# A change to a kernel

A Trainium2 kernel in raw Bass. Each change is traced through the code before it is run; then its result is given, and at the end why.

## The inputs

From the reference program:

~~~python
D_MODEL = 2048
BATCH = 1
SEQ = 256
DEPTH = 2
N_MIXERS = 2
PLE_DIM = 256
CONV_K = 31
FFN_CONV_K = 3
D_FF = 5632
DIFF_HEAD_DIM = 128
DIFF_HEADS = D_MODEL // (2 * DIFF_HEAD_DIM)
Q_BLOCK = 128
N_CONV_LAYERS = (DEPTH + 1) // 2
N_ATTN_LAYERS = DEPTH // 2
RMS_EPS = 1e-6
LN_EPS = 1e-5
MASK_VALUE = -1e30
kernel_name = "hybrid_conformer_conv_diff_attn_convffn"
_drawn_inputs = setup_inputs
def setup_inputs(seed: int = 0) -> dict:
    key = jax.random.key(seed)
    ks = jax.random.split(key, 32)
    D, F, dh = D_MODEL, D_FF, DIFF_HEAD_DIM
    na, nb = N_CONV_LAYERS, N_ATTN_LAYERS
    nrm = lambda k, shape, s: jax.random.normal(k, shape, jnp.float32) * s
    gain = lambda k, shape: 1.0 + 0.05 * jax.random.normal(k, shape, jnp.float32)
    return {
        "x": nrm(ks[0], (BATCH, SEQ, D), 1.0),
        "p": nrm(ks[1], (DEPTH, BATCH, SEQ, PLE_DIM), 1.0),
        "pre_mix_g": gain(ks[2], (DEPTH, D)),
        "post_mix_g": gain(ks[3], (DEPTH, D)),
        "conv_w_pw1": nrm(ks[4], (na, D, 2 * D), D ** -0.5),
        "conv_b_pw1": nrm(ks[5], (na, 2 * D), 0.02),
        "conv_w_dw": nrm(ks[6], (na, CONV_K, D), CONV_K ** -0.5),
        "conv_b_dw": nrm(ks[7], (na, D), 0.02),
        "conv_ln_g": gain(ks[8], (na, D)),
        "conv_ln_b": nrm(ks[9], (na, D), 0.02),
        "conv_w_pw2": nrm(ks[10], (na, D, D), D ** -0.5),
        "conv_b_pw2": nrm(ks[11], (na, D), 0.02),
        "attn_w_qkv": nrm(ks[12], (nb, D, 3 * D), D ** -0.5),
        "attn_lambda_q1": nrm(ks[13], (nb, dh), 0.1),
        "attn_lambda_k1": nrm(ks[14], (nb, dh), 0.1),
        "attn_lambda_q2": nrm(ks[15], (nb, dh), 0.1),
        "attn_lambda_k2": nrm(ks[16], (nb, dh), 0.1),
        "attn_subln_g": gain(ks[17], (nb, 2 * dh)),
        "attn_w_o": nrm(ks[18], (nb, D, D), D ** -0.5),
        "pre_ffn_g": gain(ks[19], (DEPTH, D)),
        "post_ffn_g": gain(ks[20], (DEPTH, D)),
        "ffn_w_in": nrm(ks[21], (DEPTH, D, 2 * F), D ** -0.5),
        "ffn_w_dw": nrm(ks[22], (DEPTH, FFN_CONV_K, 2 * F), FFN_CONV_K ** -0.5),
        "ffn_w_out": nrm(ks[23], (DEPTH, F, D), F ** -0.5),
        "ple_pre_g": gain(ks[24], (DEPTH, D)),
        "ple_w_gate": nrm(ks[25], (DEPTH, D, D), D ** -0.5),
        "ple_b_gate": nrm(ks[26], (DEPTH, D), 0.02),
        "ple_w_proj": nrm(ks[27], (DEPTH, PLE_DIM, D), PLE_DIM ** -0.5),
        "ple_post_g": gain(ks[28], (DEPTH, D)),
    }
def setup_inputs(seed=0):
    import zlib
    import numpy as np
    out = dict(_drawn_inputs(seed))
    spreads = {}
    factors = {'attn_lambda_q1': 64.0,
     'attn_lambda_k1': 54.752,
     'attn_subln_g': 2.691,
     'ple_pre_g': 4.48,
     'ple_b_gate': 24.143,
     'attn_lambda_q2': 6.281,
     'attn_lambda_k2': 6.853}
    for name, (base, spread) in spreads.items():
        noise = np.random.default_rng([zlib.crc32(name.encode()), seed]).standard_normal(out[name].shape)
        drawn = base * np.exp(spread * noise) if base else spread * noise
        out[name] = __import__('jax').numpy.asarray(drawn.astype(out[name].dtype))
    for name, factor in factors.items():
        out[name] = (out[name] * factor).astype(out[name].dtype)
    return out
~~~

## The kernel

This version passes the check below. Parts that the changes do not touch are left out, as marked.

~~~python
import math
from contextlib import ExitStack
import concourse.bass as bass
from concourse import mybir
F32 = mybir.dt.float32
F32R = mybir.dt.float32r
ALU = mybir.AluOpType
ACT = mybir.ActivationFunctionType
AX_X = mybir.AxisListType.X
P = 128
RING = 4
UNIT_KT = 2
# ... lines 13 to 17 left out
class Tally:
# ... lines 19 to 23 left out
    def value(self):
        return self.n if self.loop is None else self.loop[0] * self.loop[1] + self.n
# ... lines 26 to 31 left out
def plus(i, per, k):
    return k if i is None else i * per + k
def trunk(nc, t, out):
# ... lines 35 to 43 left out
    KT = D // P
# ... lines 45 to 47 left out
    UPC = KT // UNIT_KT
# ... lines 49 to 61 left out
    place, UNITS = {}, 0
    for name, units in (("pw2", NC * UPC),
# ... lines 64 to 66 left out
        place[name] = UNITS
# ... lines 68 to 70 left out
    for name in place:
        stage = name.rstrip("01")
        if name == "pw2" or stage in ("down", "gate", "proj", "gates", "v", "wo"):
# ... lines 74 to 76 left out
    ADD = {"mix0": 0, "ffn0": 1, "ple0": 2, "mix1": 3, "ffn1": 4, "ple1": 5}
    LEFT = {"ln": 0, "ffn0": 1, "ple0": 2, "mix1": 3, "attn": 4, "ffn1": 5, "ple1": 6}
    HNORM = {"mix0": 0, "ffn0": 1, "ple0": 2, "mix1": 3, "ffn1": 4, "ple1": 5}
# ... lines 80 to 185 left out
    with ctx:
        def sem(name):
            return ctx.enter_context(nc.semaphore(name))
        ps = ctx.enter_context(nc.psum_tensor("ps", [P, 8, UNIT_N], F32))
# ... lines 190 to 194 left out
        units_used = sem("units_used")
# ... lines 196 to 254 left out
        biased = sem("biased")
# ... lines 256 to 312 left out
        def _(sp):
# ... lines 314 to 317 left out
            def token_stage(name, w, units, chunks_per_loop=1):
                wv = w.rearrange("(k p) n -> p k n", p=P)
                with sp.Fori(0, w.shape[1] // (UNIT_N * chunks_per_loop)) as i:
                    for n in range(chunks_per_loop * units):
                        cc, j = divmod(n, units)
                        u = place[name] + n
                        columns = bass.ds(i * (chunks_per_loop * UNIT_N) + cc * UNIT_N, UNIT_N)
                        load(i, chunks_per_loop * units, u,
                             [(raw[:, u % RING, q], wv[:, UNIT_KT * j + q, columns]) for q in range(UNIT_KT)])
# ... lines 327 to 355 left out
            for units, c in (((), 0), ((0,), 1), ((1, 2), 2), ((3, 4), 3), (range(5, CH_GLU * UPC), None)):
                for u in units:
                    load_glu(u)
                if c is not None:
# ... lines 360 to 370 left out
            for layer in range(DEPTH):
                if layer == 1:
                    feature_stage("qk", t["attn_w_qkv"][0], 3, CH_QK)
                    token_stage("v", t["attn_w_qkv"][0, :, 2 * D:3 * D], UPC)
                    token_stage("wo", t["attn_w_o"][0], UPC)
                feature_stage(f"up{layer}", t["ffn_w_in"][layer], 2, CH_FFN)
                token_stage(f"down{layer}", t["ffn_w_out"][layer], FUPC, 2)
# ... lines 378 to 382 left out
                token_stage(f"gates{layer}", t["ple_w_gate"][layer][:, UNIT_N:], UPC)
# ... lines 384 to 449 left out
        def _(act):
            act.sem_inc(stats_done, 1)
            act.sem_inc(hstats_done, 1)
            def split(i, per, first, n):
                for u in range(first, first + n):
                    act.wait_ge(landed[u % RING], plus(i, 32 * per // RING, 32 * (u // RING + 1)))
                    act.wait_ge(units_used, plus(i, per, slot_free(u)))
                    nc.scalar.copy(w_hi[:, u % RING], raw[:, u % RING]).then_inc(hi_split, 1)
            def chunk(i, per, first, post, tail=0, done=0):
                n = UPC - max(tail, 1)
                split(i, per, first + RING + done, n - done)
# ... lines 461 to 464 left out
            def h_squares(norm, add=None, pieces=range(PIECES)):
                for n in pieces:
                    c, half, columns = piece(n)
                    if add is None:
# ... lines 469 to 489 left out
                split(None, 0, first + RING, 2)
                h_squares(left, add, range(PIECES // 2, PIECES))
                split(None, 0, first + RING + 2, 2)
            def keep_rstd(n, bank=6):
                act.wait_ge(spread, n)
                nc.scalar.copy(rstd_all[:], ps[:, bank, 0:T]).then_inc(rstd_all_ready, 1)
            def keep_columns(some):
                for g in some:
                    _, rows, of, first = groups[g]
                    act.wait_ge(cols_turned, g + 1 if g < 2 else len(groups))
                    dst = {"cols": cols, "conv": wconv}[of]
                    bank, at = column_bank(g)
                    nc.scalar.copy(dst[:, first:first + rows], ps[:, bank, at:at + rows]).then_inc(cols_ready, 1)
            keep_columns(range(1))
            h_squares("mix0", pieces=range(PIECES - HALVES))
            keep_columns(range(1, 2))
            h_squares("mix0", pieces=range(PIECES - HALVES, PIECES))
            keep_rstd(1, 4)
            keep_columns(range(2, len(groups)))
            act.wait_ge(cols_ready, len(groups))
            def gate_of(p):
                c, q = divmod(p, 2)
                if c:
                    wait_pair(act, p)
                    act.wait_ge(glu_done, p - 1)
                    source = ps[:, 4 * (c % 2) + 2 + q, 0:T]
                else:
                    act.wait_ge(glu_scaled, p + 1)
                    source = glu[:, 2 + q]
                nc.scalar.activation(glu_gate[:, q], source, ACT.Sigmoid, bias=col("conv_b_pw1", KT + p)).then_inc(gates_ready, 1)
            def square(p):
                if p < 2:
                    act.wait_ge(v_shifted, 1)
                else:
                    act.wait_ge(v_done, p + 1)
                nc.scalar.activation(vq[:, p, 1], vq[:, p, 0], ACT.Square).then_inc(squared, 1)
            def first_taps(p):
                act.wait_ge(glu_done, p + 1)
                if p >= 2:
                    act.wait_ge(v_done, p - 1)
                for n in range(2 * ACT_PAIRS):
                    k, a = divmod(n, 2)
                    if n == 1 and p >= 2:
                        continue
                    if p and k and a == 0:
                        act.wait_ge(products_added, (ACT_PAIRS - 1) * (p - 1) + (k - 1 or ACT_PAIRS - 1))
                    ins = nc.scalar.activation(acc2[:, p % 2, a] if k == 0 else products[:, k - 1, a], u_ext[:, p, n:n + T],
                                               ACT.Identity if n == 0 else ACT.Copy, scale=wconv[:, n * KT + p:n * KT + p + 1],
                                               bias=col("conv_b_dw", p) if n == 0 else 0.0)
                    if k and a == 1:
                        ins.then_inc(products_made, 1)
                        if p == PAIRS - 1 and k == 2:
                            square(p - 1)
                    if k == 0 and a == (p < 2):
                        ins.then_inc(accs_begun, 1)
            for p in range(PAIRS):
                gate_of(p)
                first_taps(p)
                if p == 2:
                    square(0)
                    square(1)
                    for n in range(PE_TAPS):
                        nc.scalar.activation(tap_diag[:, n], ident[:], ACT.Copy,
                                             scale=wconv[:, (CK - PE_TAPS + n) * KT + PAIRS - 1:(CK - PE_TAPS + n) * KT + PAIRS]).then_inc(diags_made, 1)
                if p == 1:
                    act.wait_ge(shift_made, 1)
                    nc.scalar.copy(nshift[:], ps[:, 0, 0:T]).then_inc(shift_ready, 1)
                if 3 <= p < PAIRS - 1:
                    square(p - 1)
                if p == PAIRS - 3:
                    act.wait_ge(glu_used, CH_GLU * UPC - 2 * UPC + 6)
                    split(None, 0, 0, 1)
            square(PAIRS - 1)
            nc.scalar.activation(h_sink[:, 0:1], glu_gate[:, 0, 0:1], ACT.Silu).then_inc(silu_loaded, 1)
            act.wait_ge(glu_used, CH_GLU * UPC)
            split(None, 0, 1, RING - 1)
            for g in range(KT // 2):
                act.wait_ge(scaled, g + 1)
                for kt in range(2 * g, 2 * g + 2):
                    nc.scalar.activation(vq[:, kt, 0], vq[:, kt, 0], ACT.Silu, bias=col("conv_ln_b", kt),
# ... lines 570 to 575 stand in the diff
                    def made(half):
                        if biases:
                            act.wait_ge(biased, c * HALVES + (half + 1))
                        else:
                            wait_chunk(act, name, c, half, plus(i, UPC, used(end)))
                    y_squares(c * HALVES + PIECES * ADD[add], lambda half: ps[:, c * HALVES + half], c, made)
                peeled = int(done > 0)
                if done:
# ... lines 584 to 590 stand in the diff
                    keep_rstd(4)
                    def qk_chunk(i, c, s, last):
                        per, first = 2 * UPC, place["qk"] + UPC * (c if i is None else s)
                        split(i, per, first + 2 * RING, RING)
                        act.wait_ge(units_used, plus(i, per, used(first + UPC)))
                        nc.scalar.copy(qk[:, c], ps[:, 4 * s:4 * s + 4, T:2 * T]).then_inc(low_copied, 1)
                        if not last:
                            split(i, per, first + UPC + RING, RING)
                    with act.Fori(0, CH_QK // 2 - 1) as i:
                        for s in range(2):
                            qk_chunk(i, i * 2 + s, s, False)
                    act.wait_ge(lam_sums, 2)
                    nc.scalar.activation(lam[:, 2:4], lam[:, 0:2], ACT.Exp).then_inc(lam_exps, 1)
                    qk_chunk(None, CH_QK - 2, 0, False)
                    qk_chunk(None, CH_QK - 1, 1, True)
                    def exponentials(b):
                        n = P * (b % 2 + 1)
                        act.wait_ge(max_ready, b + 1)
                        if b:
                            act.wait_ge(wts_ready, b)
                        for m in range(2):
                            ins = nc.scalar.activation(probs[:, m, 0:n], score[:, b % 2, m, 0:n], ACT.Exp,
                                                       bias=nmax[:, b % 2, m:m + 1], accum_out=esum[:, b % 2, m:m + 1])
                        ins.then_inc(exp_done, 1)
                    def copy_weights(b):
                        act.wait_ge(wts_turned, b + 1)
                        blocks = slice(0, 1) if b % 2 == 0 else slice(1, 3)
                        nc.scalar.copy(w_t[:, b // 2, blocks],
                                       ps[:, 6, 0:P * (b % 2 + 1)].rearrange("p (k q) -> p k q", q=P)).then_inc(w_t_ready, 1)
                    def copy_v(c):
                        act.wait_ge(units_used, used(place["v"] + UPC * (c + 1)))
                        for half in range(HALVES):
                            ins = nc.scalar.activation(v_sb[:, half, UNIT_N * c:UNIT_N * (c + 1)],
                                                       ps[:, 2 * (c % 2) + half], ACT.Copy, scale=rstd[:, half:half + 1])
                        ins.then_inc(v_ready, 1)
                    def o_squares(b):
                        act.wait_ge(o_copied, b + 1)
                        if b:
                            act.wait_ge(ostats_done, b)
                        nc.scalar.activation(h_sink[:, 0:2 * DH], hn[:, b % 2, 2 * DH * (b // 2):2 * DH * (b // 2 + 1)], ACT.Square,
                                             accum_out=ostat[:, b // 2, b % 2:b % 2 + 1]).then_inc(ostats_done, 1)
                    head_gain = lambda kt: lam[:, 6 + kt % 2:7 + kt % 2]
                    for a in range(STEPS):
                        if a in V_COPY:
                            copy_v(V_COPY[a])
                        split(None, 0, place["v"] + RING + V_POS[a] - V_NEW[a], V_NEW[a])
                        if a >= 2:
                            copy_weights(a - 2)
                        if a < BLOCKS:
                            exponentials(a)
                        if a > PV_LAG:
                            o_squares(a - PV_LAG - 1)
                    o_squares(BLOCKS - BPC - 1)
                    split(None, 0, place["v"] + RING + V_POS[-1], NC * UPC - V_POS[-1])
                    copy_v(NC - 1)
                    x_high("attn", head_gain, range(0, 4))
                    for b in range(BLOCKS - BPC, BLOCKS):
                        o_squares(b)
                    x_high("attn", head_gain, range(4, 12))
                    split(None, 0, place["wo"] + RING, 2)
                    x_high("attn", head_gain, range(12, KT))
                    token_stage("wo", "mix1", done=2)
                new_h(f"mix{layer}", f"ffn{layer}", lambda kt: col("pre_ffn_g", layer * KT + kt), place[f"up{layer}"])
                act.wait_ge(p_turned, layer + 1)
                nc.scalar.copy(p_x[:, :, 0], tiles[:, 14:16]).then_inc(p_hi, 1)
                keep_rstd((3, 5)[layer])
                def up_chunk(i, c, s):
                    per, first = 2 * UPC, place[f"up{layer}"] + UPC * s
                    def ahead(k):
                        split(i, per, first + UPC + RING + k, 1)
                    split(i, per, first + 2 * RING, RING)
                    act.wait_ge(units_used, plus(i, per, used(first + UPC)))
                    act.wait_ge(mid_ready, c + (layer * CH_FFN + 1))
                    nc.scalar.copy(ext[:, :, FK - 1:], ps[:, 4 * s:4 * s + 4, T:2 * T]).then_inc(low_copied, 1)
                    ahead(0)
                    act.wait_ge(set_free, c + (sets_before[f"up{layer}"] + 3))
                    for f in range(4):
                        ins = nc.scalar.activation(acc[:, f], ext[:, f, 0:T], ACT.Copy,
                                                   scale=col(f"ffn_tap{layer}0", c * 2 + (f if f < 2 else FT + f - 2)))
                    ins.then_inc(first_tap, 1)
# ... lines 671 to 680 left out
                def down_chunk(i, c, cc, last):
                    per, first = 2 * FUPC, place[f"down{layer}"] + FUPC * (c if i is None else cc)
# ... lines 683 to 704 left out
                def gate(i, c, tail=0):
# ... lines 706 to 708 left out
                    chunk(i, UPC, place[f"gates{layer}"] + (0 if i is not None else UPC * (c - 1)), post, tail)
# ... lines 710 to 722 left out
        def _(dve):
# ... lines 724 to 728 left out
            def split(i, per, first, n):
                for u in range(first, first + n):
                    dve.wait_ge(hi_split, plus(i, per, u + 1))
                    dve.wait_ge(units_used, plus(i, per, slot_free(u)))
                    nc.vector.tensor_tensor(w_lo[:, u % RING], raw[:, u % RING], w_hi[:, u % RING].bitcast(F32),
                                            ALU.subtract).then_inc(split_done, 1)
            def chunk(i, first, post, last=False, done=0):
                split(i, UPC, first + RING + done, UPC - 1 - done)
# ... lines 737 to 783 left out
            def add_bias(c, made, product, dst, scale=None):
                for half in range(HALVES):
                    made(half)
                    rows = bias[:, bass.ds(c * UNIT_N, UNIT_N)]
                    if scale is None:
# ... lines 789 to 801 left out
            dve.wait_ge(hstats_done, PIECES * (HNORM["mix0"] + 1) + 1)
# ... lines 803 to 833 left out
            def convolve(p, taps):
# ... lines 835 to 839 left out
                for n, tap in enumerate(taps):
                    a = n % 2
                    if made[a] is not None:
# ... lines 843 to 850 left out
                    if (n + 1) % each == 0 and 1 <= k < ACT_PAIRS - 1:
                        dve.wait_ge(products_made, (ACT_PAIRS - 1) * p + k + 1)
                        if k > 1:
                            dve.wait_ge(products_added, (ACT_PAIRS - 1) * p + k - 1)
                        nc.vector.tensor_tensor(sums, sums, products[:, k], ALU.add).then_inc(products_added, 1)
                dve.wait_ge(dve_step, step.value())
                dve.wait_ge(products_added, (ACT_PAIRS - 1) * p + ACT_PAIRS - 2)
            def join(p):
                both = acc2[:, p % 2]
                nc.vector.tensor_tensor(both, both, products[:, 0], ALU.add).then_inc(products_added, 1)
                dve.wait_ge(products_added, (ACT_PAIRS - 1) * (p + 1))
                if p == PAIRS - 1:
                    dve.wait_ge(pe_taps, 1)
                    step.mark(nc.vector.tensor_tensor(both[:, 0], ps[:, 6, 0:T], both[:, 0], ALU.add))
                    dve.wait_ge(dve_step, step.value())
                nc.vector.tensor_tensor(vq[:, p, 0], both[:, 0], both[:, 1], ALU.add).then_inc(v_done, 1)
            for p in range(PAIRS):
                if p == 1:
                    unscaled(1)
                gated(p)
                if p:
                    join(p - 1)
                if p == 2:
                    dve.wait_ge(shift_ready, 1)
                    dve.wait_ge(v_done, 2)
                    nc.vector.tensor_tensor(vq[:, 0:2, 0], vq[:, 0:2, 0], nshift[:].unsqueeze(1).to_broadcast([P, 2, T]),
                                            ALU.add).then_inc(v_shifted, 1)
                if 3 <= p < PAIRS - 1:
                    add_up(p - 2)
                taps = list(range(2 * ACT_PAIRS, CK - (PE_TAPS if p == PAIRS - 1 else 0)))
                convolve(p, taps if p < 2 else taps[0:1] + [1] + taps[1:])
                if p == PAIRS - 3:
                    split(None, 0, 0, 1)
            join(PAIRS - 1)
            mean = ps[:, 2, 0:T].unsqueeze(1).to_broadcast([P, 2, T])
            scale = ps[:, 7, 0:T].unsqueeze(1).to_broadcast([P, 2, T])
            def center(groups_of_two):
                for g in groups_of_two:
                    part = vq[:, 2 * g:2 * g + 2, 0]
                    nc.vector.tensor_tensor(part, part, mean, ALU.subtract).then_inc(centered, 1)
            def scale_up(g):
                dve.wait_ge(centered, g + 1)
                part = vq[:, 2 * g:2 * g + 2, 0]
                nc.vector.tensor_tensor(part, part, scale, ALU.mult).then_inc(scaled, 1)
            def low_of(g):
                tiles_of = slice(2 * g, 2 * g + 2)
                dve.wait_ge(x_hi, KT * LEFT["ln"] + 2 * (g + 1))
                nc.vector.tensor_tensor(x[:, tiles_of, 1], vq[:, tiles_of, 0], x[:, tiles_of, 0].bitcast(F32),
                                        ALU.subtract).then_inc(x_ready, 2)
            dve.wait_ge(mean_made, 1)
            center(range(1))
            dve.wait_ge(moments, 1)
            stats[0] += 1
            step.mark(nc.vector.tensor_copy(ssum[:], ps[:, 0:2, 0:1].rearrange("p a b -> p (a b)")))
            dve.wait_ge(dve_step, step.value())
            step.mark(nc.vector.tensor_tensor(ssum[:], ssum[:], ssum[:], ALU.mult))
            dve.wait_ge(dve_step, step.value())
            nc.vector.scalar_tensor_tensor(meansq[:], ps[:, 3:5, 0:1].rearrange("p a b -> p (a b)"), LN_EPS, ssum[:],
                                           ALU.add, ALU.subtract).then_inc(var_ready, 1)
            center(range(1, 3))
            dve.wait_ge(rstd_ready, stats[0])
            diagonals(lambda half: rstd[:, half:half + 1])
            center(range(3, 5))
            dve.wait_ge(spread, 2)
            scale_up(0)
            center(range(5, 6))
            scale_up(1)
            center(range(6, 7))
            low_of(0)
            split(None, 0, 1, 1)
            center(range(7, 8))
            scale_up(2)
            low_of(1)
            scale_up(3)
            split(None, 0, 2, 1)
            low_of(2)
            scale_up(4)
            scale_up(5)
            low_of(3)
            split(None, 0, 3, 1)
# ... lines 931 to 938 stand in the diff
                    dve.wait_ge(bias_landed, 16)
                def post(i, c):
                    bank = lambda half: ps[:, c * HALVES + half]
                    if biases:
                        end = place[name] + UPC * (1 if i is not None else c + 1)
                        add_bias(c, lambda half: wait_chunk(dve, name, c, half, plus(i, UPC, used(end))), bank, bank)
                    times_gain(c * HALVES + PIECES * ADD[add], c, bank, i is None and c == NC - 1)
                if done:
                    chunk(None, place[name], lambda: post(None, 0), done=done)
                peeled = int(done > 0)
                with dve.Fori(0, NC - 1 - peeled) as i:
                    step.enter(i, HALVES)
# ... lines 951 to 957 stand in the diff
                    new_h(z_pieces, "mix1", lambda kt: col("pre_mix_g", KT + kt), place["qk"])
                    rstd_diagonals()
                    def qk_chunk(i, c, s, last):
                        per, first = 2 * UPC, place["qk"] + UPC * (c if i is None else s)
                        split(i, per, first + 2 * RING, RING)
                        dve.wait_ge(low_copied, c + (sets_before["qk"] + 1))
                        step.mark(nc.vector.tensor_tensor(qk[:, c], ps[:, 4 * s:4 * s + 4, 0:T], qk[:, c], ALU.add))
                        if not last:
                            split(i, per, first + UPC + RING, 1)
                        dve.wait_ge(dve_step, step.value())
                        nc.vector.tensor_tensor(qk[:, c], qk[:, c], rstd_tiles, ALU.mult).then_inc(set_free, 1)
                        if not last:
                            split(i, per, first + UPC + RING + 1, RING - 1)
                    dve.wait_ge(rstd_all_ready, 3)
                    with dve.Fori(0, CH_QK // 2 - 1) as i:
                        step.enter(i, 2)
                        for s in range(2):
                            qk_chunk(i, i * 2 + s, s, False)
                        step.leave(CH_QK // 2 - 1)
                    dve.wait_ge(lam_landed, 64)
                    for k in range(2):
                        nc.vector.tensor_tensor_reduce(lam_rows[:, 2 * k], lam_rows[:, 2 * k], lam_rows[:, 2 * k + 1], 1.0, 0.0,
                                                       ALU.mult, ALU.add, lam[:, k:k + 1]).then_inc(lam_sums, 1)
                    qk_chunk(None, CH_QK - 2, 0, False)
                    dve.wait_ge(lam_exps, 1)
                    step.mark(nc.vector.tensor_tensor(lam[:, 4:5], lam[:, 3:4], lam[:, 2:3], ALU.subtract))
                    dve.wait_ge(dve_step, step.value())
                    step.mark(nc.vector.tensor_scalar(lam[:, 5:6], lam[:, 4:5], -LAMBDA_INIT, None, ALU.add))
                    qk_chunk(None, CH_QK - 1, 1, True)
                    def maxima(a):
                        b, n = a % 2, P * (a % 2 + 1)
                        dve.wait_ge(scores_ready, a + 1)
                        shown = mask[:, T - n:T].unsqueeze(1).to_broadcast([P, 2, n])
                        step.mark(nc.vector.scalar_tensor_tensor(
                            score[:, b, :, 0:n], ps[:, 4 + a % 2].rearrange("p (m k) -> p m k", k=T)[:, :, 0:n], SCALE, shown,
                            ALU.mult, ALU.add))
                        dve.wait_ge(dve_step, step.value())
                        step.mark(nc.vector.tensor_reduce(nmax[:, b], score[:, b, :, 0:n], AX_X, ALU.max))
                        dve.wait_ge(dve_step, step.value())
                        nc.vector.tensor_scalar(nmax[:, b], nmax[:, b], -1.0, None, ALU.mult).then_inc(max_ready, 1)
                    def weights(a):
                        b, n = a % 2, P * (a % 2 + 1)
                        dve.wait_ge(exp_done, a + 1)
                        step.mark(nc.vector.reciprocal(coef[:, b], esum[:, b]))
                        dve.wait_ge(dve_step, step.value())
                        step.mark(nc.vector.tensor_scalar(coef[:, b, 1:2], coef[:, b, 1:2], lam[:, 5:6], None, ALU.mult))
                        if a >= 2:
                            dve.wait_ge(wts_turned, a - 1)
                        step.mark(nc.vector.tensor_scalar(wts[:, b, 0:n], probs[:, 0, 0:n], coef[:, b, 0:1], None, ALU.mult))
                        dve.wait_ge(dve_step, step.value())
                        nc.vector.scalar_tensor_tensor(wts[:, b, 0:n], probs[:, 1, 0:n], coef[:, b, 1:2], wts[:, b, 0:n],
                                                       ALU.mult, ALU.add).then_inc(wts_ready, 1)
                    dve.wait_ge(pool_consts, 8)
                    def copy_o(b):
                        dve.wait_ge(pv_done, b + 1)
                        bank = 7 if b < BLOCKS - BPC else 7 - b % BPC
                        nc.vector.tensor_copy(hn[:, b % 2, 2 * DH * (b // 2):2 * DH * (b // 2 + 1)], ps[:, bank, 0:2 * DH]).then_inc(o_copied, 1)
                    def head_means(c):
                        dve.wait_ge(ostats_done, BPC * (c + 1))
                        mine = slice(HALVES * c, HALVES * (c + 1))
                        stats[0] += 1
                        nc.vector.tensor_scalar(omean[:, mine], ostat[:, mine], 1.0 / (2 * DH), RMS_EPS, ALU.mult, ALU.add).then_inc(var_ready, 1)
                    def head_norm(c):
                        dve.wait_ge(rstd_ready, stats[0])
                        dve.wait_ge(o_copied, BPC * (c + 1))
                        for half in range(HALVES):
                            part = hn[:, half, UNIT_N * c:UNIT_N * (c + 1)].rearrange("p (a e) -> p a e", e=2 * DH)
                            nc.vector.tensor_tensor(part, part, orstd[:, 2 * c:2 * c + 2, half].unsqueeze(2).to_broadcast([P, 2, 2 * DH]),
                                                    ALU.mult).then_inc(hn_ready, 1)
                    head_gain = lambda kt: lam[:, 6 + kt % 2:7 + kt % 2]
                    for a in range(STEPS):
                        if a > PV_LAG:
                            copy_o(a - PV_LAG - 1)
                        if 1 <= a <= BLOCKS:
                            weights(a - 1)
                        split(None, 0, place["v"] + RING + V_POS[a] - V_NEW[a], V_NEW[a])
                        if a < BLOCKS:
                            maxima(a)
                        c, k = divmod(a - PV_LAG - 1, BPC)
                        if c >= 1 and k == 0:
# ... lines 1038 to 1053 left out
                    token_stage("wo", "mix1", done=2)
# ... lines 1055 to 1097 left out
                def down_chunk(i, c, cc, last):
                    per, first = 2 * FUPC, place[f"down{layer}"] + FUPC * (c if i is None else cc)
# ... lines 1100 to 1112 left out
                def gate_post(i, c):
                    def made(half):
                        if i is None and not c:
                            wait_chunk(dve, f"gate{layer}", 0, half, used(place[f"gate{layer}"] + UPC))
                        else:
                            end = place[f"gates{layer}"] + UPC * (c if i is None else 1)
                            wait_chunk(dve, f"gates{layer}", c - 1, half, plus(i, UPC, used(end)))
                    if i is not None or c:
# ... lines 1121 to 1123 left out
                    dve.wait_ge(proj_ready, NC * layer + (NC if i is not None or c else 1))
# ... lines 1125 to 1128 left out
                    times_gain(c * HALVES + PIECES * ADD[f"ple{layer}"], c,
                               lambda half: z[:, half, bass.ds(c * UNIT_N, UNIT_N)], i is None and c == NC - 1)
# ... lines 1131 to 1149 left out
        def _(pe):
# ... lines 1151 to 1175 left out
            def feature_chunk(i, per, name, s, c, left, n, between=None):
# ... lines 1177 to 1190 left out
                if i is None and n == 0:
# ... lines 1192 to 1195 left out
                for j in range(UPC):
                    if i is None and n == 0:
                        pe.wait_ge(x_ready, KT * LEFT[left] + max(2 * j + 2, KT // 2))
                    product(j, (2, 3) if j < early else (0, 1, 2, 3)).then_inc(units_used, 1)
                    if between is not None:
# ... lines 1201 to 1218 left out
            def token_chunk(i, first, bank, left=None, between=lambda j: None, start_with=4):
                for j in range(UPC):
                    u = first + j
                    if left is not None:
# ... lines 1223 to 1226 left out
            def token_stage(name, left, start_with=4):
                with pe.Fori(0, NC) as i:
                    token_chunk(i, place[name], lambda half: ps[:, i * HALVES + half], left, start_with=start_with)
# ... lines 1230 to 1333 left out
            token_stage("pw2", "ln", 2)
# ... lines 1335 to 1459 left out
~~~

## The check

Each version is built for the chip and then run in the instruction-level simulator with its race detector on. The run must end, and the outputs must be finite and agree with the reference within bounds. A version can fail by a data race, a semaphore race, a deadlock, NaN or inf, wrong values, a read of memory that it has not written, or a refusal by the build. The simulator fills memory that was never written with NaN and refuses most reads of bytes that still belong to an earlier tile.

## Change 1, to the kernel above

~~~diff
--- before.py
+++ after.py
@@ -570,6 +570,8 @@
                                          scale=col("conv_ln_g", kt)).then_inc(silu_ln, 1)
                 act.wait_ge(silu_ln, 2 * g + 2)
                 nc.scalar.copy(x[:, 2 * g:2 * g + 2, 0], vq[:, 2 * g:2 * g + 2, 0]).then_inc(x_hi, 2)
+                if g in (3, 5):
+                    split(None, 0, RING + g // 2 - 1, 1)
             def token_stage(name, add, biases=False, done=0):
                 def post(i, c):
                     end = place[name] + UPC * (c + 1 if i is None else 1 + peeled)
@@ -584,7 +586,7 @@
                     chunk(None, 0, place[name], lambda: post(None, 0), done=done)
                 with act.Fori(0, NC - peeled) as i:
                     chunk(i, UPC, place[name] + UPC * peeled, lambda: post(i, i + 1 if peeled else i))
-            token_stage("pw2", "mix0", biases=True)
+            token_stage("pw2", "mix0", biases=True, done=2)
             for layer in range(DEPTH):
                 if layer == 1:
                     new_h("ple0", "mix1", lambda kt: col("pre_mix_g", KT + kt), place["qk"])
@@ -931,8 +933,11 @@
             scale_up(6)
             low_of(4)
             scale_up(7)
-            for g in range(5, KT // 2):
-                low_of(g)
+            split(None, 0, RING, 1)
+            low_of(5)
+            low_of(6)
+            split(None, 0, RING + 1, 1)
+            low_of(7)
             def token_stage(name, add, biases=False, done=0):
                 dve.wait_ge(gain_landed, 16 * (ADD[add] + 1))
                 if biases:
@@ -951,7 +956,7 @@
                     chunk(i, place[name] + UPC * peeled, lambda: post(i, i + 1 if peeled else i))
                     step.leave(NC - 1 - peeled)
                 chunk(None, place[name] + UPC * (NC - 1), lambda: post(None, NC - 1), True)
-            token_stage("pw2", "mix0", biases=True)
+            token_stage("pw2", "mix0", biases=True, done=2)
             z_pieces = lambda c, half: z[:, half, UNIT_N * c:UNIT_N * (c + 1)]
             for layer in range(DEPTH):
                 if layer == 1:
~~~

### Trace

1. Hunks in order.
 - ACT, LayerNorm loop: after `x_hi` of groups 3 and 5 it adds `split(None, 0, RING + g // 2 - 1, 1)`. This touches `raw`, `w_hi`, `landed`, `units_used` and `hi_split`.
 - ACT: `token_stage("pw2", "mix0", biases=True, done=2)`. This alters split ranges, peels chunk 0 and touches `biased` and `ps`.
 - DVE, after `scale_up(7)`: `split(None, 0, RING, 1)`, `low_of(5)`, `low_of(6)`, `split(None, 0, RING + 1, 1)`, `low_of(7)`. This touches `w_lo`, `split_done` and `x`.
 - DVE: the same `done=2` for pw2. This alters split ranges, the loop trips and the PSUM waits of `post`.

2. Numbers. KT = 16, `UNIT_KT = 2`, so UPC = 8. pw2 covers `NC * UPC` units. Bank indices `c * HALVES + half` fill 8 banks, so NC = 4 and HALVES = 2. pw2 is the first entry of `place`, so its place is 0 and its units are 0..31: chunk c owns units 8c..8c+7 and banks 2c and 2c+1. RING is 4.

3. Which units do the added ACT splits take? At g = 3, `g // 2 - 1` is 0, so unit 4. At g = 5 it is 1, so unit 5. Units 0..3 were split before. The order 4, 5 matches the `hi_split` counts 5 and 6 that DVE waits for through `u + 1`. Each unit is split once.

4. Can the early ACT splits deadlock? Unit 4 takes slot 0, which PE frees by using unit 0. That needs early x tiles: `low_of(0)` for 2 tiles, and even a demand for 8 tiles would need only `low_of(3)`. `low_of(3)` needs `x_hi` of group 3, which ACT increments before its split at g = 3. DVE's scale_ups up to 5 stand before `low_of(3)` and need centering and the `spread` wait before `scale_up(0)`. Unit 5 needs unit 1 used, under the same conditions. The raw refill of slots 0 and 1 follows DVE's splits of units 0 and 1, both issued before `low_of(2)`. The printed waits make no cycle.

5. Can DVE block ACT? DVE's split of unit 4 waits for `hi_split` 5, given at ACT's g = 3. `low_of(5)` needs group 5's `x_hi`, which precedes ACT's second split. `low_of(6)` needs ACT's g = 6, which comes after split 5, and split 5 needs unit 1 used. Unit 1 depends on nothing after `low_of(3)`. DVE's split of unit 5 then finds `hi_split` 6. This closes.

6. ACT's pw2 stage. Peeled `chunk(None, 0, 0, ..., done=2)`: n = 7, and the split starts at 0 + 4 + 2 = 6 for 5 units, 6..10. The tail lines of `chunk` are left out; before the change the same helper covered 4..10 and the rest. The loop has `NC - 1` = 3 trips: first = 8, so units 12..18 at i = 0 and 28..34 at i = 2. The ranges continue exactly. Its post waits `biased` for `c * HALVES + (half + 1)` with c = i + 1: values 3 and 4 at i = 0, 7 and 8 at i = 2. That is the order in which DVE serves chunks 1..3. This side is consistent; its non-bias branch even uses `end` with `1 + peeled`.

7. DVE's pw2 stage: the ranges. Peeled chunk 0: `split(i, UPC, first + RING + done, UPC - 1 - done)` gives 6..10. The loop runs `NC - 1 - peeled` = 2 trips with first = 8: units 12..18, then 20..26. The last chunk has first = 24. The trip count passed to `step.leave` is also 2, with HALVES marks per trip as before. The ranges hold.

8. DVE's pw2 stage: the PSUM wait. The lines are `end = place[name] + UPC * (1 if i is not None else c + 1)` and `wait_chunk(dve, name, c, half, plus(i, UPC, used(end)))`. Does the value match the chunk once c is i + 1?
 - Peeled: c = 0, end = 8: chunk 0 complete. Right.
 - i = 0, c = 1: end = 8, value used(8) + 0. Chunk 1 owns units 8..15 and completes only at used(16). One chunk short.
 - i = 1, c = 2: value used(8) + 8 = used(16), while chunk 2 needs used(24). Short again.
 - Last: i is None, c = 3, end = 32. Right.
 Before the change c was i, so `1` was correct. "wo" also uses `done=2`, but without `biases`, so it never evaluates this line.

9. Does something else order DVE behind PE? The preceding splits at i = 0 end with unit 18 in slot 2, whose last user is unit 14. Freeing it means units 8..14 are used, so about 15 units are used. Unit 15, the last of chunk 1, is not covered; it writes banks 2 and 3. The split waits therefore bring DVE close but leave the final accumulation open. `hi_split` from ACT carries only the same slot knowledge. ACT's squares wait for `biased`, which DVE itself produces, so they add no order.

10. Could `wait_chunk` cover it by its `c` and `half`? Its body is left out. It takes the units value as an argument, and ACT's version and `gate_post` both compute that value for the exact chunk. If it uses another signal for half 0, half 1 still appears to rest on the value. On the printed lines the wait is stale for at least one half.

11. What is touched? `add_bias` gets `bank` as both product and destination, so DVE reads and writes banks 2 and 3 while PE may still be accumulating unit 15 there. The Trainium skill's PSUM page says TensorE writing and VectorE accessing one bank and quadrant at once is a collision and is not arbitrated. The same pair of accesses is also unordered on the same bytes: a bias could be added before unit 15's product is summed.

12. Weighing. The early splits close on printed waits, and the ranges are continuous. The stale `end` in DVE's biased post, for c = 1 and c = 2, leaves its accesses unordered against the last unit of the chunk whatever the timing, so the race detector should meet it before values are compared. Wrong values would be the secondary effect. The forecast is a data race on PSUM between PE and DVE in pw2; the only reserve is the unprinted body of `wait_chunk`.

Verdict before the run: it fails with a data race (chance of passing: 6 in 100).

### Result

The version failed with a data race.

~~~text
PsumBankConflict: PSUM bank conflict (core 0): DVE READ(ps) and the earlier PE WRITE(ps) both use PSUM bank 3, partitions 0-31, and nothing orders them: the earlier instruction is PE instruction #798 and engine DVE is only synchronized with PE instructions through #792.
Prior Instruction I-9897 :  PE Matmult out=[dt.float32@ps_set:R[PE_tmp_9778][[4096, 128], [1, 512]]] in=[dt.float32r@w_hi_52_set+3584:[[4096, 128], [1, 512]], dt.float32r@x_50_set+8064:[[8192, 128], [1, 128]]] start_tensor_calc=False stop_tensor_calc=True tile_size=(128, 128) tile_position=(0, 0)  update:S[units_used]++1
Current Instruction I-6445 : DVE TensorTensor out=[dt.float32@ps_set:R[DVE_tmp_6452][[4096, 128], [1, 512]]] in=[dt.float32@ps_set:R[DVE_tmp_6452][[4096, 128], [1, 512]], dt.float32@bias_102_set:R[DVE_tmp_6440][[2048, 128], [1, 512]]] op=AluOpType.add  update:S[biased]++1
~~~

## Trying a fix

Step 8 found this: the biased `post` on DVE keeps `1` in `end` although c is now i + 1. The message fits it: bank 3 is chunk 1, half 1, and the DVE READ carrying `biased` is synchronized with PE through #792, short of the closing Matmult #798. The count must gain `peeled`.

~~~diff
--- before.py
+++ after.py
@@ -946,5 +946,5 @@
                     bank = lambda half: ps[:, c * HALVES + half]
                     if biases:
-                        end = place[name] + UPC * (1 if i is not None else c + 1)
+                        end = place[name] + UPC * (1 + int(done > 0) if i is not None else c + 1)
                         add_bias(c, lambda half: wait_chunk(dve, name, c, half, plus(i, UPC, used(end))), bank, bank)
                     times_gain(c * HALVES + PIECES * ADD[add], c, bank, i is None and c == NC - 1)
~~~

With `done=2`, `end` becomes 16 in the loop, so the waits for half 1 of chunks 1 and 2 rest on used(16) and used(24). The peeled and last chunks keep 8 and 32, and ACT already uses the same sum. PE reaches these counts from splits that precede `post`, apart from the tail units, which the left-out part of `chunk` likely serves as in "wo". The remaining risk is a second fault in the early splits or in left-out bodies. Chance of passing: 88 in 100.

The patched version passed the check.

The run confirms that the longer wait removes the race and that the early splits end without a deadlock in the simulator; the patched version was not run on a chip. The patch cures the fault and gives up no part of the change: DVE now waits for the chunk that it reads. ACT's `end` already had the term, so no other printed place needs mending. What the forecast says of the tail units is a guess at left-out lines of `chunk`.

## Why change 1 failed

A VectorE access to a PSUM bank and quadrant must be ordered against the TensorE writes there; to read the finished sum, it must come after the chunk's last matmul into that bank. The rule comes from the message and from the Trainium skill's PSUM page, which wants TensorE writes and VectorE accesses to one bank and quadrant kept apart. Before the change, `done` was 0 in pw2, so trip and chunk agreed. The hardware does not arbitrate, so a chip could report an error and hold wrong data; that was not run.

The trace in hindsight. The forecast was right. Step 8 decided it, by running `end` at i = 0 and i = 1, and step 11 turned it into the bank conflict reported; both hold for bank 3. Step 9's "about 15" rests on the left-out `slot_free`, and steps 8 and 10 on the left-out `used` and `wait_chunk`. Step 10's reserve is settled: half 1 at least was unordered. DVE serves half 0, in bank 2, first, and the message names bank 3, so likely something in the left-out body of `wait_chunk` ordered half 0. If so, steps 9, 11 and 12 say too much where they count bank 2 among the unordered accesses. The patched version keeps the early splits, so the deadlock doubts of steps 4 and 5 are settled for the simulator.

To carry over. When a loop's first trip is peeled and the body is called with i + 1, recompute every semaphore target that is formed from i with a fixed constant, on each engine: here ACT's `end` already carried `1 + peeled` and DVE's did not.
